# A change to a kernel

A Trainium2 kernel in Tile. Each change is traced through the code before it is run; then its result is given, and at the end why.

## The inputs

From the reference program:

~~~python
D_MODEL = 1024
BATCH = 1
SEQ = 256
DEPTH = 2
N_MIXERS = 4
PLE_DIM = 256
ALPHA = (2 * DEPTH) ** 0.25
BETA = (8 * DEPTH) ** -0.25
LN_EPS = 1e-5
RMS_EPS = 1e-6
FOX_HEADS = 16
FOX_HEAD_DIM = D_MODEL // FOX_HEADS
Q_BLOCK = 128
LRU_WIDTH = 1280
LRU_BLOCKS = 10
LRU_BLOCK_DIM = LRU_WIDTH // LRU_BLOCKS
LRU_CONV = 4
LRU_C = 8.0
CONF_KERNEL = 31
GDN_HEADS = 8
GDN_HEAD_DIM = D_MODEL // GDN_HEADS
GDN_CONV = 4
GDN_CHUNK = 64
D_FF = 2816
N_EXPERTS = 8
TOP_K = 2
D_EXPERT = 3584
MOE_BLOCK = 256
N_FOX = len(range(0, DEPTH, N_MIXERS))
N_LRU = len(range(1, DEPTH, N_MIXERS))
N_CONV = len(range(2, DEPTH, N_MIXERS))
N_GDN = len(range(3, DEPTH, N_MIXERS))
N_DENSE = len(range(0, DEPTH, 2))
N_MOE = len(range(1, DEPTH, 2))
kernel_name = "hybrid_fox_rglru_conformer_gdn_moe_trunk"
~~~

The reference program's inputs, by name, type and shape:

~~~text
x: float32 [1, 256, 1024]
p: float32 [2, 1, 256, 256]
ln_mix_g: float32 [2, 1024]
ln_mix_b: float32 [2, 1024]
ln_ffn_g: float32 [2, 1024]
ln_ffn_b: float32 [2, 1024]
ple_w: float32 [2, 256, 1024]
ple_gate_w: float32 [2, 1024, 1024]
fox_w_in: float32 [1, 1024, 3088]
fox_b_f: float32 [1, 16]
fox_w_out: float32 [1, 1024, 1024]
lru_w_in: float32 [1, 1024, 2560]
lru_conv_w: float32 [1, 4, 1280]
lru_conv_b: float32 [1, 1280]
lru_w_a: float32 [1, 10, 128, 128]
lru_b_a: float32 [1, 1280]
lru_w_x: float32 [1, 10, 128, 128]
lru_b_x: float32 [1, 1280]
lru_lambda: float32 [1, 1280]
lru_w_out: float32 [1, 1280, 1024]
cv_w_in: float32 [0, 1024, 2048]
cv_b_in: float32 [0, 2048]
cv_dw_w: float32 [0, 31, 1024]
cv_dw_b: float32 [0, 1024]
cv_ln_g: float32 [0, 1024]
cv_ln_b: float32 [0, 1024]
cv_w_out: float32 [0, 1024, 1024]
cv_b_out: float32 [0, 1024]
gdn_w_in: float32 [0, 1024, 4112]
gdn_conv_w: float32 [0, 4, 3072]
gdn_a_log: float32 [0, 8]
gdn_dt_bias: float32 [0, 8]
gdn_norm_g: float32 [0, 128]
gdn_w_out: float32 [0, 1024, 1024]
ffn_w_gu: float32 [1, 1024, 5632]
ffn_w_down: float32 [1, 2816, 1024]
moe_w_router: float32 [1, 1024, 8]
moe_b_router: float32 [1, 8]
moe_w_gu: float32 [1, 8, 1024, 7168]
moe_w_down: float32 [1, 8, 3584, 1024]
~~~

## The kernel

This version passes the check below. Parts that the changes do not touch are left out, as marked.

~~~python
from contextlib import ExitStack
import concourse.bass as bass
import concourse.tile as tile
from concourse import mybir
from concourse._compat import with_exitstack
F32 = mybir.dt.float32
F32R = mybir.dt.float32r
BF16 = mybir.dt.bfloat16
I32 = mybir.dt.int32
U32 = mybir.dt.uint32
AF = mybir.ActivationFunctionType
ALU = mybir.AluOpType
AX = mybir.AxisListType
PSUM = bass.MemoryType.PSUM
P = 128
S = 256
NT = S // P
D = 1024
KD = D // P
ALPHA = 4 ** 0.25
LN_EPS = 1e-5
HEADS = 16
DH = 64
D_FF = 2816
PLE = 256
LRU_W = 1280
LRU_B = LRU_W // P
N_EXP = 8
D_EXP = 3584
# ... lines 30 to 38 stand in the diff
    def __init__(self, nc, pool):
# ... lines 40 to 45 stand in the diff
        i = len(self.raws)
        src, _, loads = self.todo[i]
        if self.pool2 is not None and i % (N_RAW + N_RAW2) >= N_RAW:
            raw = self.pool2.tile(list(src.shape), F32, tag="raw2", name=f"raw{i}", bufs=N_RAW2)
        else:
            raw = self.pool.tile(list(src.shape), F32, tag="raw", name=f"raw{i}", bufs=N_RAW)
        step = src.shape[1] // loads
        for q in range(loads):
            self.nc.sync.dma_start(raw[:, q * step:(q + 1) * step, :], src[:, q * step:(q + 1) * step, :])
        self.raws.append(raw)
    def _split_one(self):
        nc, n = self.nc, len(self.parts)
        i, q = divmod(n, 2)
        raw, (src, lo_engine, _) = self.raws[i], self.todo[i]
        half = src.shape[1] // 2
        shape = [P, half, src.shape[2]]
        hi = self.pool.tile(shape, F32R, tag="whi", name=f"whi{n}", bufs=N_PIECE)
        lo = self.pool.tile(shape, F32R, tag="wlo", name=f"wlo{n}", bufs=N_PIECE)
        piece = raw[:, q * half:(q + 1) * half, :]
        nc.scalar.copy(hi, piece)
        lo_engine.tensor_sub(lo, piece, hi.bitcast(F32))
        self.parts.append((hi, lo))
        if q:
            self.raws[i] = None
# ... lines 70 to 78 stand in the diff
        i = 2 * self.used
        halves = self.parts[i], self.parts[i + 1]
        self.parts[i] = self.parts[i + 1] = None
        half = self.todo[self.used][0].shape[1] // 2
        self.used += 1
        def w(k):
            hi, lo = halves[k // half]
            return hi[:, k % half, :], lo[:, k % half, :]
        return w
@with_exitstack
def hybrid_trunk_kernel(ctx: ExitStack, tc: tile.TileContext, x, p, ln_mix_g, ln_mix_b, ln_ffn_g, ln_ffn_b,
                        ple_w, ple_gate_w, fox_w_in, fox_b_f, fox_w_out, lru_w_in, lru_conv_w, lru_conv_b,
                        lru_w_a, lru_b_a, lru_w_x, lru_b_x, lru_lambda, lru_w_out, ffn_w_gu, ffn_w_down,
                        moe_w_router, moe_b_router, moe_w_gu, moe_w_down, out):
    nc = tc.nc
    V, A, T, G = nc.vector, nc.scalar, nc.tensor, nc.gpsimd
    consts = ctx.enter_context(tc.tile_pool(name="consts", bufs=1))
    keep = ctx.enter_context(tc.tile_pool(name="keep", bufs=1))
    wpool = ctx.enter_context(tc.tile_pool(name="wpool", bufs=1))
    ps = ctx.enter_context(tc.tile_pool(name="ps", bufs=1, space=PSUM))
    dense = ExitStack()
    act = dense.enter_context(tc.tile_pool(name="act", bufs=1))
    uid = [0]
    def nm(s):
        uid[0] += 1
        return f"{s}_{uid[0]}"
    def bank(tag):
        return ps.tile([P, 512], F32, tag=tag, name=nm(tag), bufs={"acc": 4, "mm": 2, "tr": 2}[tag])
    def slab(shape, dt=F32):
        return act.tile(shape, dt, tag="slab", name=nm("slab"), bufs=N_SLAB)
    def x_tile():
        return keep.tile([P, D], F32, tag="x", name=nm("x"), bufs=4)
    HALF = [slice(0, 512), slice(512, 1024)]
    TOK = [slice(0, P), slice(P, 2 * P)]
    ws = Stream(nc, wpool)
# ... lines 114 to 117 left out
    def moe_cols(e, up, j, h):
        c = up * D_EXP + 512 * j
        return moe_w_gu[0, e][512 * h:512 * (h + 1), c:c + 512].rearrange("(k p) n -> p k n", p=P)
    def add_ple(i, lo=None):
        ws.add(rows(ple_w[i], 0), lo)
    def add_gate(i):
        for c in range(4):
            ws.add(cols(ple_gate_w[i], 256 * c))
    for g in range(2):
        for part in range(3):
            for c in range(2):
                ws.add(cols(fox_w_in[0], part * D + g * 512 + c * 256), loads=1 if g + part + c else 2)
    for c in range(4):
        ws.add(rows(fox_w_out[0], 256 * c))
    add_ple(0, G)
    NJ = D_FF // 256
    for j in range(NJ):
        ws.add(cols(ffn_w_gu[0], 256 * j), None if j else G)
        ws.add(cols(ffn_w_gu[0], D_FF + 256 * j))
        if 0 < j < NJ - 1:
            ws.add(rows(ffn_w_down[0], 256 * (j - 1)))
    for j in (NJ - 2, NJ - 1):
        ws.add(rows(ffn_w_down[0], 256 * j))
    add_gate(0)
    for j in range(5):
        ws.add(cols(lru_w_in[0], LRU_W + 256 * j))
    for j in range(5):
        ws.add(cols(lru_w_in[0], 256 * j))
    for j in range(5):
        ws.add(rows(lru_w_out[0], 256 * j))
    LAST = N_EXP * NG
    def new_pair(s):
        return 0 < s < LAST and s % (2 * NG) == 0
    def add_gu(s, up):
        if s < LAST:
            ws.add(moe_cols(s // NG, up, s % NG, 0), None if s + up else G)
            ws.add(moe_cols(s // NG, up, s % NG, 1), None if s + up else G)
    def add_down(s):
        if s:
# ... lines 157 to 162 stand in the diff
            add_down(s)
        else:
# ... lines 165 to 172 stand in the diff
        t = x_tile()
# ... lines 174 to 180 stand in the diff
    G.iota(diff_i, pattern=[[1, P]], base=0, channel_multiplier=-1)
    ident = consts.tile([P, P], F32, name="ident")
    V.tensor_scalar(ident, diff_i, 0.0, None, op0=ALU.is_equal)
    ident_r = consts.tile([P, P], F32R, name="ident_r")
# ... lines 185 to 191 stand in the diff
    V.tensor_scalar(before, diff_i, 0.0, None, op0=ALU.is_gt)
    ones_b = consts.tile([P, P], BF16, name="ones_b")
    V.memset(ones_b, 1.0)
    maskc = consts.tile([P, P], BF16, name="maskc")
    V.tensor_scalar(maskc, diff_i, 0.0, NEG, op0=ALU.is_gt, op1=ALU.mult)
    slot_i = consts.tile([P, P], I32, name="slot_i")
    G.iota(slot_i, pattern=[[1, P]], base=0, channel_multiplier=0)
    slots = consts.tile([P, P], F32, name="slots")
# ... lines 200 to 218 stand in the diff
        T.matmul(o, ll, rh, start=False, stop=last)
    def tok_cols(o, xT, w, tb, k0=0, nk=KD, first=True, last=True):
        for k in range(nk):
# ... lines 222 to 237 stand in the diff
                        first and q == 0 and k == 0, last and q == n_p - 1 and k == 1)
    ln_gb = {}
    def load_ln(key, g, b):
        ts = []
        for v in (g, b):
            t = keep.tile([P, D], F32, tag="lngb", name=nm("lngb"), bufs=2)
            nc.sync.dma_start(t, v.rearrange("(o d) -> o d", o=1).broadcast_to([P, D]))
            ts.append(t)
        ln_gb[key] = ts
    def norm_stats(t, n, st):
        V.bn_stats(st[:, n, :], t[:, HALF[n]])
    def norm_apply(t, st, key):
        g, b = ln_gb[key]
        mv = keep.tile([P, 2], F32, tag="lnmv", name=nm("lnmv"), bufs=2)
# ... lines 252 to 262 stand in the diff
        t, st = x_tile(), new_stats()
# ... lines 264 to 271 stand in the diff
            t = keep.tile([P, PLE], F32, tag="praw", name=nm("praw"), bufs=2)
            nc.sync.dma_start(t, p[i, 0, TOK[tb], :])
            ts.append(t)
        return ts
    def p_transpose(ts):
        b = bank("tr")
        for tb in range(NT):
            for k in range(2):
                T.transpose(b[:, k * S + tb * P:k * S + (tb + 1) * P], ts[tb][:, k * P:(k + 1) * P], ident)
        hi = keep.tile([P, 2, S], F32R, tag="pTh", name=nm("pTh"), bufs=1)
        lo = keep.tile([P, 2, S], F32R, tag="pTl", name=nm("pTl"), bufs=1)
        bv = b.rearrange("p (k t) -> p k t", k=2)
        A.copy(hi, bv)
        V.tensor_sub(lo, bv, hi.bitcast(F32))
        return hi, lo
    def ple_proj(pT, new):
        ph, pl = pT
        w = ws.take()
        r = []
        for tb in range(NT):
            t = new()
            for n in range(2):
                b = bank("mm")
                for k in range(2):
                    hi, lo = w(k)
                    mm3(b, ph[:, k, TOK[tb]], pl[:, k, TOK[tb]], hi[:, HALF[n]], lo[:, HALF[n]], k == 0, k == 1)
# ... lines 298 to 311 stand in the diff
                done(tb, n)
    def log1p_exp_neg(z, shape, name):
        def t_(s):
            return consts.tile(shape, F32, name=f"{name}_{s}")
        e, d, q, q2, s = t_("e"), t_("d"), t_("q"), t_("q2"), t_("s")
        V.scalar_tensor_tensor(e, z, -1.0, z, op0=ALU.mult, op1=ALU.min)
        A.activation(e, e, AF.Exp)
# ... lines 319 to 321 left out
        V.tensor_mul(q2, q, q)
        V.tensor_scalar(s, q2, 2.0 / 15, 2.0 / 13, op0=ALU.mult, op1=ALU.add)
        for c in (11, 9, 7, 5, 3, 1):
            V.tensor_mul(s, s, q2)
            V.tensor_scalar_add(s, s, 2.0 / c)
        V.tensor_mul(s, s, q)
# ... lines 328 to 334 stand in the diff
    V.tensor_sub(wf_l, wf_raw, wf_h.bitcast(F32))
    fps = bank("tr")
# ... lines 337 to 343 stand in the diff
    for tb in range(NT):
        T.transpose(fzv[:, tb, :], fzT[:, TOK[tb]], ident[:HEADS, :HEADS])
    fz = consts.tile([P, NT, HEADS], F32, name="fz")
    V.tensor_copy(fz, fzv)
    l1 = log1p_exp_neg(fz, [P, NT, HEADS], "lf")
    logf = consts.tile([P, NT, HEADS], F32, name="logf")
    V.scalar_tensor_tensor(logf, fz, 0.0, l1, op0=ALU.min, op1=ALU.subtract)
# ... lines 351 to 358 stand in the diff
    ap = att.enter_context(tc.tile_pool(name="att", bufs=1))
    def in_proj(g):
        qk = {"q": [], "k": []}
        for which, crow, src in (("q", 64, cT), ("k", 65, ncT)):
            for c in range(2):
                t = slab([P, 4, S])
                G.memset(t[64:128, :, :], 0.0)
                G.memset(t[64:66, :, :], 1.0)
                h0 = g * 8 + c * 4
                nc.sync.dma_start(t[crow:crow + 1, :, :], src[h0:h0 + 4, :])
                w = ws.take()
                tv = t.rearrange("p (t two) s -> p t two s", two=2)
                b = bank("mm")
                bv = b.rearrange("p (t s) -> p t s", t=2)
                for u in range(2):
                    feat_cols(bv[:, u, :], xT, w, u)
                for two in range(2):
                    src_ps = bv[two * 64:(two + 1) * 64, :, :]
                    if which == "q":
                        A.mul(tv[0:64, :, two, :], src_ps, DH ** -0.5)
                    else:
                        V.tensor_copy(tv[0:64, :, two, :], src_ps)
                qk[which].append(t)
        vt = slab([P, NT, 512])
        w0, w1 = ws.take(), ws.take()
        for tb in range(NT):
            b = bank("mm")
            tok_cols(b[:, 0:256], xT, w0, tb)
            tok_cols(b[:, 256:512], xT, w1, tb)
            A.copy(vt[:, tb, :], b)
        return qk["q"], qk["k"], vt
    def attend(g, qs, ks, vt, oT):
        for tb in range(NT):
            nk = tb + 1
            hp = 4 // nk
            kw = nk * P
# ... lines 395 to 397 left out
            for h0 in range(0, 8, hp):
                if h0 % 4 == 0:
                    obs.append(bank("acc"))
                b = bank("mm")
                bv = b.rearrange("p (h s) -> p h s", h=hp)
                for h in range(hp):
                    hh = h0 + h
                    T.matmul(bv[:, h, :], qs[hh // 4][:, hh % 4, TOK[tb]], ks[hh // 4][:, hh % 4, 0:kw],
                             start=True, stop=False)
                    T.matmul(bv[:, h, kw - P:], ident_b, maskc, start=False, stop=True)
                V.tensor_reduce(nmx[:, h0:h0 + hp], bv, axis=AX.X, op=ALU.max, negate=True)
                pr = ap.tile([P, hp, kw], F32, tag="pr", name=nm("pr"), bufs=3)
                for h in range(hp):
                    A.activation(pr[:, h, :], bv[:, h, :], AF.Exp, bias=nmx[:, h0 + h:h0 + h + 1],
                                 accum_out=ssum[:, h0 + h:h0 + h + 1])
                pb = bank("tr")
                pv = pb.rearrange("p (h k q) -> p h k q", h=hp, k=nk)
                for h in range(hp):
                    for k in range(nk):
                        T.transpose(pv[:, h, k, :], pr[:, h, k * P:(k + 1) * P], ident)
                prT = ap.tile([P, hp, nk, P], F32, tag="prT", name=nm("prT"), bufs=3)
                V.tensor_copy(prT, pv)
                for h in range(hp):
                    hh = h0 + h
                    pair = (hh // 2) * P
                    for k in range(nk):
                        T.matmul(obs[-1][:, (hh % 4) * P:(hh % 4 + 1) * P], prT[:, h, k, :], vt[:, k, pair:pair + P],
# ... lines 425 to 431 stand in the diff
                obv = ob.rearrange("p (a two d) -> p a two d", two=2, d=DH)
                for two in range(2):
                    src = obv.rearrange("p (q w) two d -> p q w two d", w=2)[:, :, two, two, :]
                    V.tensor_mul(ov[:, 2 * q:2 * q + 2, two, :], src,
                                 rv[:, 2 * q:2 * q + 2, two, None].to_broadcast([P, 2, DH]))
            transposed(lambda k: o[:, k * P:(k + 1) * P], tb, oT[g])
    oT = new_xT()
    qkv = in_proj(0)
    p0 = p_load(0)
    load_ln("mix0", ln_mix_g[0], ln_mix_b[0])
    pT = p_transpose(p0)
# ... lines 443 to 445 left out
    att.close()
    def half_parts(yT, c, w):
        hi, lo = yT[c // 2]
        k = 2 * (c % 2)
        return hi[:, k:k + 2, :], lo[:, k:k + 2, :], w
    def accumulators():
        return [[bank("acc") for _ in range(2)] for _ in range(NT)]
    accs = accumulators()
    for c in range(2):
# ... lines 455 to 468 stand in the diff
    chan = consts.tile([80, P], F32, name="chan")
    nc.sync.dma_start(chan[0:40, :], lru_conv_w[0].rearrange("k (c p) -> (k c) p", p=P))
    for n, v in enumerate((lru_conv_b, lru_b_a, lru_b_x, lru_lambda)):
        nc.sync.dma_start(chan[40 + 10 * n:50 + 10 * n, :], v[0].rearrange("(c p) -> c p", p=P))
    wr_raw = consts.tile([P, KD, N_EXP], F32, name="wr_raw")
    nc.sync.dma_start(wr_raw, moe_w_router[0].rearrange("(k p) n -> p k n", p=P))
    br_b = consts.tile([P, N_EXP], F32, name="br_b")
    nc.sync.dma_start(br_b, moe_b_router.broadcast_to([P, N_EXP]))
    wax = []
    for c in range(0, LRU_B, 4):
        n = min(4, LRU_B - c)
        t = slab([P, 2, 4, P])
        for k, w in enumerate((lru_w_a, lru_w_x)):
            nc.sync.dma_start(t[:, k, 0:n, :], w[0][c:c + n].rearrange("n i j -> i n j"))
        wax.append(t)
    ff = ExitStack()
    fp = ff.enter_context(tc.tile_pool(name="ff", bufs=1))
    accs = accumulators()
    def ff_up(j):
        wg, wu = ws.take(), ws.take()
        hh = fp.tile([P, 2, S], F32R, tag="hh", name=nm("hh"), bufs=3)
        hl = fp.tile([P, 2, S], F32R, tag="hl", name=nm("hl"), bufs=3)
        for c in range(2):
# ... lines 492 to 498 stand in the diff
            V.tensor_sub(hl[:, c, :], sl, hh[:, c, :].bitcast(F32))
        return hh, hl
    held = ff_up(0)
    for j in range(1, NJ):
        h_new = ff_up(j)
        if j < NJ - 1:
            part = (*held, ws.take())
            for tb in range(NT):
                row_chunks(accs[tb], [part], tb, j == 1, False)
            held = h_new
    parts = [(*held, ws.take()), (*h_new, ws.take())]
    xT = new_xT()
# ... lines 511 to 517 stand in the diff
    b = bank("tr")
    T.transpose(b[:, 0:80], chan, ident[0:80, 0:80])
    ch = consts.tile([P, 80], F32, name="ch")
    V.tensor_copy(ch, b[:, 0:80])
# ... lines 522 to 528 stand in the diff
    V.tensor_add(sp8, sp8, l1)
    V.tensor_scalar_mul(sp8, sp8, -8.0)
    lru = ExitStack()
    lp = lru.enter_context(tc.tile_pool(name="lru", bufs=1))
    GRP = [range(0, 4), range(4, 8), range(8, 10)]
    def blocks():
        t = [slab([P, 4, S]) for _ in range(3)]
# ... lines 536 to 540 left out
    def gates(c):
        b = bank("tr")
        T.matmul(b[:, 0:S], wax[c // 4][:, 0, c % 4, :], us[c], start=True, stop=True)
        T.matmul(b[:, S:2 * S], wax[c // 4][:, 1, c % 4, :], us[c], start=True, stop=True)
        A.activation(rs_[c], b[:, 0:S], AF.Sigmoid, bias=ch[:, 50 + c:51 + c])
        sig.append(A.activation(is_[c], b[:, S:2 * S], AF.Sigmoid, bias=ch[:, 60 + c:61 + c]))
        G.tensor_mul(is_[c], is_[c], us[c])
# ... lines 548 to 579 stand in the diff
                    u, m = ut[q][:, 0:n, :], rt[q][:, 0:n, :]
# ... lines 581 to 587 stand in the diff
                    n = len(grp)
                    m = rt[q][:, 0:n, :]
                    sq_i = A.activation(m, m, AF.Sqrt)
                    V.tensor_mul(it[q][:, 0:n, :], it[q][:, 0:n, :], m)
# ... lines 592 to 601 stand in the diff
            A.activation(ge, gv, AF.Gelu_apprx_tanh)
        for t in range(2):
# ... lines 604 to 615 stand in the diff
    self32 = persist([P, NT, N_EXP], F32, "self32")
    wt = persist([P, NT, N_EXP], F32, "wt")
    posm = persist([P, NT, N_EXP], F32, "posm")
# ... lines 619 to 625 stand in the diff
                T.transpose(b[:, k * P:(k + 1) * P], x3[tb][:, h * 512 + k * P:h * 512 + (k + 1) * P], ident)
            (V.tensor_copy if h else A.copy)(x3T[:, 4 * h:4 * h + 4, :], b.rearrange("p (k t) -> p k t", k=4))
        def small(s, w=N_EXP, dt=F32):
            return consts.tile([P, w], dt, tag=s, name=nm(s), bufs=2)
        lgT_ps = bank("tr")
        for k in range(KD):
            T.matmul(lgT_ps[0:N_EXP, 0:P], wr_raw[:, k, :], x3T[:, k, :], start=k == 0, stop=k == KD - 1)
        lgT = consts.tile([N_EXP, P], F32, tag="lgT", name=nm("lgT"), bufs=2)
        V.tensor_copy(lgT, lgT_ps[0:N_EXP, 0:P])
        lg_ps = bank("tr")
        T.transpose(lg_ps[:, 0:N_EXP], lgT, ident[0:N_EXP, 0:N_EXP])
# ... lines 637 to 648 left out
        if tb:
            T.matmul(o, ones_b, sel[:, 0, :], start=True, stop=False)
        T.matmul(o, before, sel[:, tb, :], start=tb == 0, stop=True)
        V.scalar_tensor_tensor(posm[:, tb, :], o, 1.0, self32[:, tb, :], op0=ALU.add, op1=ALU.mult)
        V.tensor_scalar_add(posm[:, tb, :], posm[:, tb, :], -1.0)
        def weights():
            w1, w2 = small("w1", 1), small("w2", 1)
            V.tensor_sub(w2, mx[:, 1:2], mx[:, 0:1])
            A.activation(w2, w2, AF.Exp)
            V.tensor_scalar_add(w1, w2, 1.0)
            V.reciprocal(w1, w1)
            V.tensor_mul(w2, w2, w1)
            V.tensor_scalar_mul(s1, s1, w1)
            V.scalar_tensor_tensor(wt[:, tb, :], s2, w2, s1, op0=ALU.mult, op1=ALU.add)
        return weights
    pos_ps = bank("mm")
# ... lines 665 to 676 stand in the diff
        A.copy(x3h[tb], x3[tb])
        (V if tb else G).tensor_sub(x3l[tb], x3[tb], x3h[tb].bitcast(F32))
    def gather(e0):
        oh = []
        for tb in range(NT):
            t = mp.tile([P, 2 * CAP], F32R, tag=f"oh{tb}", name=nm("oh"), bufs=1)
            for e in range(2):
                V.tensor_scalar(t[:, e * CAP:(e + 1) * CAP], slots, posm[:, tb, e0 + e:e0 + e + 1], None,
                                op0=ALU.is_equal)
            oh.append(t)
        xe = [(mp.tile([P, 4, S], F32R, tag="xe", name=nm("xe"), bufs=4),
               mp.tile([P, 4, S], F32R, tag="xe", name=nm("xe"), bufs=4)) for _ in range(2)]
        for d in range(KD):
            b = bank(("tr", "mm")[d % 2])
            for part, src in enumerate((x3h, x3l)):
                for tb in range(NT):
                    T.matmul(b[:, part * S:(part + 1) * S], src[tb][:, d * P:(d + 1) * P], oh[tb],
                             start=tb == 0, stop=tb == NT - 1)
            A.copy(xe[d // 4][0][:, d % 4, :], b[:, 0:S])
            V.tensor_copy(xe[d // 4][1][:, d % 4, :], b[:, S:2 * S])
        ohT = []
        for e in range(2):
            b = bank("tr")
            br = b.bitcast(F32R)
            for tb in range(NT):
                T.transpose(br[:, TOK[tb]], oh[tb][:, e * CAP:(e + 1) * CAP], ident_r)
            t = mp.tile([P, S], F32R, tag="ohT", name=nm("ohT"), bufs=4)
            A.copy(t, b[:, 0:S])
            ohT.append(t)
        return xe, ohT
    def moe_gu_half(o, xe, col, k0):
        tok_cols(o, xe, ws.take(), col, k0, 4, k0 == 0, k0 == 4)
    def moe_h_transpose(h):
        b = bank("tr")
        for k in range(4):
            T.transpose(b[:, k * P:(k + 1) * P], h[:, k * P:(k + 1) * P], ident)
        hT = mp.tile([P, 4, P], F32R, tag="hT", name=nm("hT"), bufs=1)
        hTl = mp.tile([P, 4, P], F32R, tag="hTl", name=nm("hTl"), bufs=1)
        bv = b.rearrange("p (k t) -> p k t", k=4)
        A.copy(hT, bv)
        V.tensor_sub(hTl, bv, hT.bitcast(F32))
        return hT, hTl
    def moe_down(y, hT, hTl, j):
        ch_ = [ws.take()]
        for c in range(2):
            for n in range(2):
                for k in range(2):
                    hi, lo = ch_[c](k)
                    mm3(y[n], hT[:, 2 * c + k, :], hTl[:, 2 * c + k, :], hi[:, HALF[n]], lo[:, HALF[n]],
                        j == 0 and c == 0 and k == 0, j == NG - 1 and c == 1 and k == 1)
# ... lines 727 to 748 stand in the diff
            V.tensor_scalar_add(pz, posm[:, tb, e:e + 1], -float(CAP))
            t = lt.tile([P, CAP], F32R, tag=f"oh{tb}", name=nm("oh"), bufs=1)
            V.tensor_scalar(t, slots, pz, None, op0=ALU.is_equal)
            oh.append(t)
        for d in range(KD):
            b = bank("mm")
            for n, src in enumerate((x3h, x3l)):
                for tb in range(NT):
                    T.matmul(b[:, 0:CAP], src[tb][:, d * P:(d + 1) * P], oh[tb],
                             start=n == 0 and tb == 0, stop=n == 1 and tb == NT - 1)
            V.tensor_copy(xe[:, d * CAP:(d + 1) * CAP], b[:, 0:CAP])
        V.memset(y, 0.0)
        for j in range(NG):
            gu = []
            for up in range(2):
# ... lines 764 to 808 stand in the diff
    for tb in range(NT):
        t = x_tile()
        A.mul(t, x3[tb], ALPHA)
        acc.append(t)
    cnt_ps = pos_ps[0:1, 32:32 + N_EXP]
    for tb in range(NT):
        T.matmul(cnt_ps, ones_b[:, 0:1], sel[:, tb, :], start=tb == 0, stop=tb == NT - 1)
    V.tensor_copy(cnt[:, 0:N_EXP], cnt_ps)
    V.tensor_reduce(cnt[:, N_EXP:N_EXP + 1], cnt_ps, axis=AX.X, op=ALU.max)
    h = hT = y = None
    for s in range(LAST + 1):
        e, j = divmod(s, NG)
        pe, pj = divmod(s - 1, NG)
# ... lines 822 to 824 left out
        if pj == 0:
            y = [bank("acc") for _ in range(2)]
        def down():
            hT = moe_h_transpose(h)
            return hT
        if new_pair(s):
            pairs[e // 2] = gather(e)
            hT = moe_h_transpose(h)
            moe_down(y, *hT, pj)
        if s < LAST:
            xe = pairs[e // 2][0]
            gb = bank("mm")
            moe_gu_half(gb, xe, e % 2, 0)
        if s and not new_pair(s):
            hT = moe_h_transpose(h)
        if s < LAST:
            moe_gu_half(gb, xe, e % 2, 4)
            sl = mp.tile([P, 512], F32, tag="sl", name=nm("sl"), bufs=2)
            A.activation(sl, gb, AF.Silu)
# ... lines 844 to 850 stand in the diff
            moe_gu_half(ub, xe, e % 2, 4)
# ... lines 852 to 860 stand in the diff
        st = new_stats()
        for n in range(2):
            norm_stats(acc[tb], n, st)
        norm_apply(acc[tb], st, "ffn1")
# ... lines 865 to 871 stand in the diff
        "lru_lambda", "lru_w_out", "ffn_w_gu", "ffn_w_down", "moe_w_router", "moe_b_router", "moe_w_gu",
        "moe_w_down"]
_OUTS = [((1, S, D), "float32")]
def kernel(**inputs):
    import numpy as _np
    import concourse.bacc as _bacc
# ... lines 878 to 882 left out
    for name in _INS:
        a = _np.ascontiguousarray(inputs[name])
        arrays[f"in_{name}_dram"] = a
        args.append(nc.dram_tensor(f"in_{name}_dram", a.shape, _mybir.dt.from_np(a.dtype), kind="ExternalInput").ap())
    for i, (shape, dtype) in enumerate(_OUTS):
        dt = _mybir.dt.from_np(_np.dtype(dtype))
        args.append(nc.dram_tensor(f"out_{i}_dram", shape, dt, kind="ExternalOutput").ap())
# ... lines 890 to 894 left out
~~~

## The check

Each version is built for the chip and then run in the instruction-level simulator with its race detector on. The run must end, and the outputs must be finite and agree with the reference within bounds. A version can fail by a data race, a semaphore race, a deadlock, NaN or inf, wrong values, a read of memory that it has not written, or a refusal by the build. The simulator fills memory that was never written with NaN and refuses most reads of bytes that still belong to an earlier tile. Tile gives a tile its slot at its first write; tiles of one tag take their slots in the order in which the code first writes them, while other ready work may be reordered; a deadlock over slots is found when the kernel is built.

## Change 1, to the kernel above

~~~diff
--- before.py
+++ after.py
@@ -30,9 +30,9 @@
 NG = D_EXP // 512
 CAP = 128
 NEG = -1.0e30
-N_RAW = 4
-N_RAW2 = 2
-N_PIECE = 6
+N_RAW = 5
+N_RAW2 = 4
+N_PIECE = 5
 N_SLAB = 16
 LATE_STEP = (N_EXP - 2) * NG + 4
 class Stream:
@@ -40,6 +40,7 @@
         self.nc, self.pool, self.pool2 = nc, pool, None
         self.todo, self.raws, self.parts = [], [], []
         self.used = 0
+        self.limit = None
     def add(self, src, lo=None, loads=1):
         self.todo.append((src, lo or self.nc.vector, loads))
     def _load_one(self):
@@ -70,9 +71,12 @@
     def ahead(self):
         n = len(self.todo)
         ring = N_RAW + (N_RAW2 if self.pool2 is not None else 0)
-        while len(self.raws) < min(n, self.used + N_PIECE // 2 + ring):
+        while len(self.raws) < min(n, self.used + (N_PIECE + 1) // 2 + ring):
             self._load_one()
-        while len(self.parts) < min(2 * n, 2 * self.used + N_PIECE):
+        upto = min(2 * n, 2 * self.used + max(N_PIECE, 2))
+        if self.limit is not None:
+            upto = min(upto, max(self.limit, 2 * self.used + 2))
+        while len(self.parts) < upto:
             self._split_one()
     def take(self):
         self.ahead()
@@ -157,6 +161,7 @@
             e, j = divmod(s - 1, NG)
             ws.add(rows(moe_w_down[0, e], 512 * j))
             ws.add(rows(moe_w_down[0, e], 512 * j + 256))
+    add_ple(1, G)
     for s in range(LAST + 1):
         if not new_pair(s):
             add_gu(s, 0)
@@ -165,8 +170,6 @@
             add_down(s)
             add_gu(s, 0)
         add_gu(s, 1)
-        if s == LAST - 3:
-            add_ple(1)
     add_gate(1)
     xcur = []
     for tb in range(NT):
@@ -174,7 +177,7 @@
         nc.sync.dma_start(t, x[0, TOK[tb], :])
         xcur.append(t)
     wf_raw = consts.tile([P, KD, HEADS], F32, name="wf_raw")
-    A.dma_start(wf_raw, fox_w_in[0][:, 3 * D:].rearrange("(k p) n -> p k n", p=P))
+    nc.sync.dma_start(wf_raw, fox_w_in[0][:, 3 * D:].rearrange("(k p) n -> p k n", p=P))
     bf = consts.tile([HEADS, 1], F32, name="bf")
     A.dma_start(bf, fox_b_f.rearrange("o h -> h o"))
     diff_i = consts.tile([P, P], I32, name="diff_i")
@@ -185,7 +188,9 @@
     V.tensor_scalar(ident_r, diff_i, 0.0, None, op0=ALU.is_equal)
     ident_b = consts.tile([P, P], BF16, name="ident_b")
     V.tensor_scalar(ident_b, diff_i, 0.0, None, op0=ALU.is_equal)
-    triu_ones = consts.tile([P, 2 * P], F32, name="triu_ones")
+    fox = x_tile()
+    triu_ones, fzT, cT, ncT = (fox[:, S * i:S * (i + 1)] for i in range(4))
+    fzT, cT, ncT = fzT[0:HEADS, :], cT[0:HEADS, :], ncT[0:HEADS, :]
     V.memset(triu_ones, 1.0)
     V.tensor_scalar(triu_ones[:, 0:P], diff_i, 0.0, None, op0=ALU.is_ge)
     before = consts.tile([P, P], BF16, name="before")
@@ -200,19 +205,26 @@
     V.tensor_copy(slots, slot_i)
     nhalf = consts.tile([P, 1], F32, name="nhalf")
     G.memset(nhalf, -0.5)
+    def splits_after(*ins):
+        with ExitStack() as st:
+            for i in ins:
+                st.enter_context(tc.issue_after(i.ins))
+            ws.limit = None
+            ws.ahead()
     def transposed(get, tb, dst):
         b = bank("tr")
         for k in range(4):
             T.transpose(b[:, k * P:(k + 1) * P], get(k), ident)
         bv = b.rearrange("p (k t) -> p k t", k=4)
         hi, lo = dst
-        A.copy(hi[:, :, TOK[tb]], bv)
-        V.tensor_sub(lo[:, :, TOK[tb]], bv, hi[:, :, TOK[tb]].bitcast(F32))
+        return (A.copy(hi[:, :, TOK[tb]], bv),
+                V.tensor_sub(lo[:, :, TOK[tb]], bv, hi[:, :, TOK[tb]].bitcast(F32)))
     def new_xT():
         return [(slab([P, 4, S], F32R), slab([P, 4, S], F32R)) for _ in range(2)]
     def x_transpose(xt, tb, dst, half=None):
         for h in range(2) if half is None else (half,):
-            transposed(lambda k: xt[:, h * 512 + k * P:h * 512 + (k + 1) * P], tb, dst[h])
+            ins = transposed(lambda k: xt[:, h * 512 + k * P:h * 512 + (k + 1) * P], tb, dst[h])
+        return ins
     def mm3(o, lh, ll, rh, rl, first, last):
         T.matmul(o, lh, rh, start=first, stop=False)
         T.matmul(o, lh, rl, start=False, stop=False)
@@ -222,16 +234,17 @@
             xh, xl = xT[(k0 + k) // 4]
             kk = (k0 + k) % 4
             mm3(o, xh[:, kk, TOK[tb]], xl[:, kk, TOK[tb]], *w(k), first and k == 0, last and k == nk - 1)
-    def feat_cols(o, xT, w, c):
+    def feat_cols(o, xT, w, c, k0=0, nk=KD, first=True, last=True):
         sl = slice(c * P, (c + 1) * P)
-        for k in range(KD):
+        for k in range(k0, k0 + nk):
             xh, xl = xT[k // 4]
             hi, lo = w(k)
-            mm3(o, hi[:, sl], lo[:, sl], xh[:, k % 4, :], xl[:, k % 4, :], k == 0, k == KD - 1)
+            mm3(o, hi[:, sl], lo[:, sl], xh[:, k % 4, :], xl[:, k % 4, :],
+                first and k == k0, last and k == k0 + nk - 1)
     def row_chunks(accs, parts, tb, first, last):
         n_p = len(parts)
-        for n in range(2):
-            for q, (yh, yl, w) in enumerate(parts):
+        for q, (yh, yl, w) in enumerate(parts):
+            for n in range(2):
                 for k in range(2):
                     hi, lo = w(k)
                     mm3(accs[n], yh[:, k, TOK[tb]], yl[:, k, TOK[tb]], hi[:, HALF[n]], lo[:, HALF[n]],
@@ -252,11 +265,12 @@
         V.bn_aggr(mv, st)
         rstd = keep.tile([P, 1], F32, tag="lnrs", name=nm("lnrs"), bufs=2)
         G.tensor_scalar_add(rstd, mv[:, 1:2], LN_EPS)
-        G.tensor_tensor(rstd, rstd, nhalf, op=ALU.pow)
+        ins = G.tensor_tensor(rstd, rstd, nhalf, op=ALU.pow)
         for ns in HALF:
             V.scalar_tensor_tensor(t[:, ns], t[:, ns], mv[:, 0:1], g[:, ns], op0=ALU.subtract, op1=ALU.mult)
         for ns in HALF:
             V.scalar_tensor_tensor(t[:, ns], t[:, ns], rstd, b[:, ns], op0=ALU.mult, op1=ALU.add)
+        return ins
     def new_stats():
         return keep.tile([P, 2, 6], F32, tag="lnst", name=nm("lnst"), bufs=2)
     def residual_norm(accs, xt, key):
@@ -264,8 +278,7 @@
         for n in range(2):
             V.scalar_tensor_tensor(t[:, HALF[n]], xt[:, HALF[n]], ALPHA, accs[n], op0=ALU.mult, op1=ALU.add)
             norm_stats(t, n, st)
-        norm_apply(t, st, key)
-        return t
+        return t, norm_apply(t, st, key)
     def p_load(i):
         ts = []
         for tb in range(NT):
@@ -298,14 +311,14 @@
                 A.copy(t[:, HALF[n]], b)
             r.append(t)
         return r
-    def ple_gate(xs, xT, ple, done):
+    def ple_gate(xs, xT, ple, new_sg, done):
         for n in range(2):
             w0, w1 = ws.take(), ws.take()
             for tb in range(NT):
                 b = bank("mm")
                 tok_cols(b[:, 0:256], xT, w0, tb)
                 tok_cols(b[:, 256:512], xT, w1, tb)
-                sg = keep.tile([P, 512], F32, tag="sg", name=nm("sg"), bufs=2)
+                sg = new_sg()
                 A.activation(sg, b, AF.Sigmoid)
                 V.tensor_mul(sg, sg, ple[tb][:, HALF[n]])
                 V.tensor_add(xs[tb][:, HALF[n]], xs[tb][:, HALF[n]], sg)
@@ -328,7 +341,8 @@
         return s
     xT = new_xT()
     for tb in range(NT):
-        x_transpose(xcur[tb], tb, xT)
+        ins = x_transpose(xcur[tb], tb, xT)
+    splits_after(*ins)
     wf_h = consts.tile([P, KD, HEADS], F32R, name="wf_h")
     wf_l = consts.tile([P, KD, HEADS], F32R, name="wf_l")
     A.copy(wf_h, wf_raw)
@@ -337,7 +351,6 @@
     for k in range(KD):
         xh, xl = xT[k // 4]
         mm3(fps[:HEADS, 0:S], wf_h[:, k, :], wf_l[:, k, :], xh[:, k % 4, :], xl[:, k % 4, :], k == 0, k == KD - 1)
-    fzT = consts.tile([HEADS, S], F32, name="fzT")
     V.tensor_scalar(fzT, fps[:HEADS, 0:S], bf, None, op0=ALU.add)
     fz_ps = bank("tr")
     fzv = fz_ps[:, 0:NT * HEADS].rearrange("p (t h) -> p t h", t=NT)
@@ -351,8 +364,6 @@
     cb = bank("tr")
     T.matmul(cb[:HEADS, 0:S], logf[:, 0, :], triu_ones, start=True, stop=False)
     T.matmul(cb[:HEADS, P:S], logf[:, 1, :], triu_ones[:, 0:P], start=False, stop=True)
-    cT = consts.tile([HEADS, S], F32, name="cT")
-    ncT = consts.tile([HEADS, S], F32, name="ncT")
     V.tensor_copy(cT, cb[:HEADS, 0:S])
     A.mul(ncT, cb[:HEADS, 0:S], -1.0)
     att = ExitStack()
@@ -425,7 +436,7 @@
                                  start=k == 0, stop=k == nk - 1)
             rs = ap.tile([P, 8], F32, tag="rs", name=nm("rs"), bufs=2)
             V.reciprocal(rs, ssum)
-            o = ap.tile([P, 512], F32, tag="o", name=nm("o"), bufs=2)
+            o = keep.tile([P, 512], F32, tag="yh", name=nm("o"), bufs=2)
             ov = o.rearrange("p (q two d) -> p q two d", two=2, d=DH)
             rv = rs.rearrange("p (q two) -> p q two", two=2)
             for q, ob in enumerate(obs):
@@ -455,14 +466,17 @@
         part = half_parts(oT, c, ws.take())
         for tb in range(NT):
             row_chunks(accs[tb], [part], tb, c == 0, False)
+    ws.limit = 2 * ws.used + 5
     parts = [half_parts(oT, c, ws.take()) for c in (2, 3)]
     xT = new_xT()
     x1 = []
     for tb in range(NT):
         row_chunks(accs[tb], parts, tb, False, True)
-        x1.append(residual_norm(accs[tb], xcur[tb], "mix0"))
+        t, ins = residual_norm(accs[tb], xcur[tb], "mix0")
+        x1.append(t)
         if tb == 0:
             x_transpose(x1[0], 0, xT)
+    splits_after(ins)
     ple = ple_proj(pT, lambda: slab([P, D]))
     x_transpose(x1[1], 1, xT)
     load_ln("ffn0", ln_ffn_g[0], ln_ffn_b[0])
@@ -492,7 +506,7 @@
             b = bank("mm")
             feat_cols(b[:, 0:S], xT, wg, c)
             feat_cols(b[:, S:2 * S], xT, wu, c)
-            sl = fp.tile([P, S], F32, tag="sl", name=nm("sl"), bufs=3)
+            sl = keep.tile([P, S], F32, tag=("yh", "yl")[c], name=nm("sl"), bufs=2)
             A.activation(sl, b[:, 0:S], AF.Silu)
             V.tensor_mul(sl, sl, b[:, S:2 * S])
             A.copy(hh[:, c, :], sl)
@@ -511,7 +525,8 @@
     x2 = []
     for tb in range(NT):
         row_chunks(accs[tb], parts, tb, False, True)
-        x2.append(residual_norm(accs[tb], x1[tb], "ffn0"))
+        t, ins = residual_norm(accs[tb], x1[tb], "ffn0")
+        x2.append(t)
         x_transpose(x2[tb], tb, xT)
     ff.close()
     load_ln("mix1", ln_mix_g[1], ln_mix_b[1])
@@ -522,7 +537,7 @@
     lam = ch[:, 70:80]
     sp8 = consts.tile([P, LRU_B], F32, name="sp8")
     xT3 = new_xT()
-    ple_gate(x2, xT, ple, lambda tb, n: x_transpose(x2[tb], tb, xT3, n))
+    ple_gate(x2, xT, ple, lambda: slab([P, 512]), lambda tb, n: x_transpose(x2[tb], tb, xT3, n))
     xT = xT3
     l1 = log1p_exp_neg(lam, [P, LRU_B], "sp")
     V.tensor_scalar(sp8, lam, -1.0, 0.0, op0=ALU.mult, op1=ALU.max)
@@ -548,32 +563,36 @@
         V.tensor_scalar_mul(rs_[c], rs_[c], sp8[:, c:c + 1])
     for j in range(5):
         w = ws.take()
-        b = bank("mm")
-        bv = b.rearrange("p (t s) -> p t s", t=2)
-        for t in range(2):
-            feat_cols(bv[:, t, :], xT, w, t)
+        if j == 0:
+            bv = [bank("acc")[:, 0:S] for _ in range(2)]
+            for k0 in (0, 4):
+                for t in range(2):
+                    feat_cols(bv[t], xT, w, t, k0, 4, k0 == 0, k0 == 4)
+        else:
+            b = bank("mm")
+            bv = [b[:, 0:S], b[:, S:2 * S]]
+            for t in range(2):
+                feat_cols(bv[t], xT, w, t)
         for t in range(2):
             c = 2 * j + t
             u = us[c]
-            A.activation(u, bv[:, t, :], AF.Identity, bias=ch[:, 40 + c:41 + c], scale=ch[:, 30 + c:31 + c])
+            A.activation(u, bv[t], AF.Identity, bias=ch[:, 40 + c:41 + c], scale=ch[:, 30 + c:31 + c])
             for k in range(3):
                 sh = 3 - k
-                V.scalar_tensor_tensor(u[:, sh:], bv[:, t, 0:S - sh], ch[:, 10 * k + c:10 * k + c + 1], u[:, sh:],
+                V.scalar_tensor_tensor(u[:, sh:], bv[t][:, 0:S - sh], ch[:, 10 * k + c:10 * k + c + 1], u[:, sh:],
                                        op0=ALU.mult, op1=ALU.add)
-        if j > 1:
-            gates(2 * j - 4)
-            gates(2 * j - 3)
+        for c in {2: (0, 1), 3: (2, 3), 4: (4, 5, 6, 7)}.get(j, ()):
+            gates(c)
     gate_ps = []
-    for j, tag in enumerate(("mm", "mm", "tr", "tr", "mm")):
+    for j, tag in enumerate(("mm", "mm", "tr", "tr", "acc")):
         w = ws.take()
         b = bank(tag)
         for t in range(2):
             feat_cols(b[:, t * S:(t + 1) * S], xT, w, t)
         gate_ps.append(b)
-        if j < 2:
-            gates(2 * j + 6)
-            gates(2 * j + 7)
-        if j == 1:
+        if j == 0:
+            gates(8)
+            gates(9)
             with tc.issue_after(sig[-1].ins):
                 for q, grp in enumerate(GRP):
                     n = len(grp)
@@ -581,7 +600,7 @@
                     A.activation(u, m, AF.Exp)
                     sq = slab([P, 4, S])
                     th = A.activation(sq[:, 0:n, :], m, AF.Tanh, scale=-1.0)
-                    A.activation(m, u, AF.Square)
+                    G.tensor_mul(m, u, u)
                     V.scalar_tensor_tensor(m, m, 1.0, sq[:, 0:n, :], op0=ALU.add, op1=ALU.mult)
             with tc.issue_after(th.ins):
                 for q, grp in enumerate(GRP):
@@ -592,10 +611,11 @@
                     for c in grp:
                         V.tensor_tensor_scan(rs_[c], us[c], is_[c], 0.0, op0=ALU.mult, op1=ALU.add)
     accs = accumulators()
+    pT = p_transpose(p_load(1))
     parts = []
     for j in range(5):
-        yh = lp.tile([P, 2, S], F32R, tag="yh", name=nm("yh"), bufs=2)
-        yl = lp.tile([P, 2, S], F32R, tag="yl", name=nm("yl"), bufs=2)
+        yh = keep.tile([P, 2, S], F32R, tag="yh", name=nm("yh"), bufs=2)
+        yl = keep.tile([P, 2, S], F32R, tag="yl", name=nm("yl"), bufs=2)
         ge = lp.tile([P, 2, S], F32, tag="ge", name=nm("ge"), bufs=2)
         gv = gate_ps[j].rearrange("p (t s) -> p t s", t=2)
         with tc.issue_after(sq_i.ins):
@@ -604,12 +624,18 @@
             V.tensor_mul(ge[:, t, :], ge[:, t, :], rs_[2 * j + t])
         A.copy(yh, ge)
         V.tensor_sub(yl, ge, yh.bitcast(F32))
+        if j == 3:
+            ws.limit = 2 * ws.used + 5
         parts.append((yh, yl, ws.take()))
         if j < 3:
             for tb in range(NT):
                 row_chunks(accs[tb], parts, tb, j == 0, False)
             parts = []
     lru.close()
+    dense.close()
+    moe = ExitStack()
+    mp = moe.enter_context(tc.tile_pool(name="moe", bufs=1))
+    ws.pool2 = mp
     def persist(shape, dt, name):
         return consts.tile(shape, dt, name=name)
     sel = persist([P, NT, N_EXP], BF16, "sel")
@@ -619,7 +645,7 @@
     cnt = persist([1, N_EXP + 1], I32, "cnt")
     x3, acc = [], []
     def route(tb):
-        x3T = keep.tile([P, KD, P], F32, tag="x", name=nm("x3T"), bufs=4)
+        x3T = keep.tile([P, KD, P], F32, tag=("x", "lngb")[tb], name=nm("x3T"), bufs=(4, 2)[tb])
         for h in range(2):
             b = bank("tr")
             for k in range(4):
@@ -665,12 +691,12 @@
     wts = []
     for tb in range(NT):
         row_chunks(accs[tb], parts, tb, False, True)
-        x3.append(residual_norm(accs[tb], x2[tb], "mix1"))
+        t, ins = residual_norm(accs[tb], x2[tb], "mix1")
+        x3.append(t)
+        if tb:
+            splits_after(ins)
+            ple = ple_proj(pT, x_tile)
         wts.append(route(tb))
-    dense.close()
-    moe = ExitStack()
-    mp = moe.enter_context(tc.tile_pool(name="moe", bufs=1))
-    ws.pool2 = mp
     x3h = [mp.tile([P, D], F32R, name=f"x3h{tb}") for tb in range(NT)]
     x3l = [mp.tile([P, D], F32R, name=f"x3l{tb}") for tb in range(NT)]
     for tb in range(NT):
@@ -727,22 +753,24 @@
             if c == 0:
                 ch_.append(ws.take())
     def moe_split(y):
-        yh = mp.tile([P, D], F32R, tag="yh", name=nm("yh"), bufs=1)
-        yl = mp.tile([P, D], F32R, tag="yl", name=nm("yl"), bufs=1)
+        r = []
         for n in range(2):
-            A.copy(yh[:, HALF[n]], y[n])
-            V.tensor_sub(yl[:, HALF[n]], y[n], yh[:, HALF[n]].bitcast(F32))
-        return yh, yl
-    def moe_combine(e, ohT, yh, yl):
+            yh = keep.tile([P, 512], F32R, tag="yh", name=nm("yh"), bufs=2)
+            yl = keep.tile([P, 512], F32R, tag="yl", name=nm("yl"), bufs=2)
+            A.copy(yh, y[n])
+            V.tensor_sub(yl, y[n], yh.bitcast(F32))
+            r.append((yh, yl))
+        return r
+    def moe_combine(e, ohT, ys):
         for tb in range(NT):
-            for n in range(2):
+            for n, (yh, yl) in enumerate(ys):
                 b = bank("acc")
-                T.matmul(b, ohT[:, TOK[tb]], yl[:, HALF[n]], start=True, stop=False)
-                T.matmul(b, ohT[:, TOK[tb]], yh[:, HALF[n]], start=False, stop=True)
+                T.matmul(b, ohT[:, TOK[tb]], yl, start=True, stop=False)
+                T.matmul(b, ohT[:, TOK[tb]], yh, start=False, stop=True)
                 V.scalar_tensor_tensor(acc[tb][:, HALF[n]], b, wt[:, tb, e:e + 1], acc[tb][:, HALF[n]],
                                        op0=ALU.mult, op1=ALU.add)
     def late_expert(lt, big, e):
-        xe, y, w0, w1 = big
+        xe, y, w0, w1, h, hT = big
         oh = []
         for tb in range(NT):
             pz = lt.tile([P, 1], F32, tag="pz", name=nm("pz"), bufs=2)
@@ -764,45 +792,42 @@
                 b = bank("mm")
                 for k in range(KD):
                     w = (w0, w1)[k % 2]
-                    nc.sync.dma_start(w[:, HALF[0]], moe_cols(e, up, j, k // 4)[:, k % 4, :])
-                    T.matmul(b, xe[:, k * CAP:(k + 1) * CAP], w[:, HALF[0]], start=k == 0, stop=k == KD - 1)
+                    nc.sync.dma_start(w, moe_cols(e, up, j, k // 4)[:, k % 4, :])
+                    T.matmul(b, xe[:, k * CAP:(k + 1) * CAP], w, start=k == 0, stop=k == KD - 1)
                 gu.append(b)
-            h = lt.tile([P, 512], F32, tag="sl", name=nm("sl"), bufs=1)
             A.activation(h, gu[0], AF.Silu)
             V.tensor_mul(h, h, gu[1])
             b = bank("mm")
             for k in range(4):
                 T.transpose(b[:, k * P:(k + 1) * P], h[:, k * P:(k + 1) * P], ident)
-            hT = lt.tile([P, 4, P], F32, tag="hT", name=nm("hT"), bufs=1)
-            V.tensor_copy(hT, b.rearrange("p (k t) -> p k t", k=4))
+            V.tensor_copy(hT, b)
             for k in range(4):
-                w = (w0, w1)[k % 2]
-                nc.sync.dma_start(w, moe_w_down[0, e][(4 * j + k) * P:(4 * j + k + 1) * P, :])
-                for n in range(2):
+                for n, w in enumerate((w0, w1)):
+                    nc.sync.dma_start(w, moe_w_down[0, e][(4 * j + k) * P:(4 * j + k + 1) * P, HALF[n]])
                     b = bank("mm")
-                    T.matmul(b, hT[:, k, :], w[:, HALF[n]], start=True, stop=True)
+                    T.matmul(b, hT[:, k * P:(k + 1) * P], w, start=True, stop=True)
                     V.tensor_add(y[:, HALF[n]], y[:, HALF[n]], b)
         for tb in range(NT):
             b = bank("mm")
             T.transpose(b[:, 0:P], oh[tb].bitcast(F32), ident)
-            ohT = lt.tile([P, 4, P], F32, tag="hT", name=nm("ohT"), bufs=1)
-            V.tensor_copy(ohT[:, 0, :], b[:, 0:P])
+            V.tensor_copy(hT[:, 0:P], b[:, 0:P])
             for n in range(2):
                 b = bank("mm")
-                T.matmul(b, ohT[:, 0, :], y[:, HALF[n]], start=True, stop=True)
+                T.matmul(b, hT[:, 0:P], y[:, HALF[n]], start=True, stop=True)
                 V.scalar_tensor_tensor(acc[tb][:, HALF[n]], b, wt[:, tb, e:e + 1], acc[tb][:, HALF[n]],
                                        op0=ALU.mult, op1=ALU.add)
     def value(c):
         return nc.values_load(cnt[0:1, c:c + 1], min_val=0, max_val=S,
                               skip_runtime_bounds_check_because="an expert gets at most all tokens")
     def late_experts():
-        big = [x_tile(), x_tile()] + [keep.tile([P, D], F32, tag="lngb", name=nm("lngb"), bufs=2) for _ in range(2)]
+        big = [keep.tile([P, D], F32, tag="lngb", name=nm("late"), bufs=2) for _ in range(2)]
+        big += [keep.tile([P, 512], F32, tag=t, name=nm("late"), bufs=2) for t in ("yh", "yl")]
+        big += [mp.tile([P, 512], F32, tag="sl", name=nm("late"), bufs=2), mp.tile([P, 512], F32, tag="hT", name=nm("late"), bufs=1)]
         with tc.tile_pool(name="late", bufs=1) as lt:
             with tc.If(value(N_EXP) > CAP):
                 for e in range(N_EXP):
                     with tc.If(value(e) > CAP):
                         late_expert(lt, big, e)
-    p1 = p_load(1)
     pairs = {0: gather(0)}
     for w in wts:
         w()
@@ -844,7 +869,7 @@
         if s and not new_pair(s):
             moe_down(y, *hT, pj)
         if s and pj == NG - 1:
-            yh, yl = moe_split(y)
+            ys = moe_split(y)
         if s < LAST:
             ub = bank("mm")
             moe_gu_half(ub, xe, e % 2, 0)
@@ -852,9 +877,7 @@
             V.tensor_mul(sl, sl, ub)
             h = sl
         if s and pj == NG - 1:
-            moe_combine(pe, pairs[pe // 2][1][pe % 2], yh, yl)
-        if s == LAST - 3:
-            ple = ple_proj(p_transpose(p1), x_tile)
+            moe_combine(pe, pairs[pe // 2][1][pe % 2], ys)
     xT = [(mp.tile([P, 4, S], F32R, tag="xe", name=nm("xe"), bufs=4),
            mp.tile([P, 4, S], F32R, tag="xe", name=nm("xe"), bufs=4)) for _ in range(2)]
     for tb in range(NT):
@@ -865,7 +888,7 @@
         x_transpose(acc[tb], tb, xT)
     def store(tb, n):
         nc.sync.dma_start(out[0, TOK[tb], HALF[n]], acc[tb][:, HALF[n]])
-    ple_gate(acc, xT, ple, store)
+    ple_gate(acc, xT, ple, lambda: mp.tile([P, 512], F32, tag="sl", name=nm("sg"), bufs=2), store)
     moe.close()
 _INS = ["x", "p", "ln_mix_g", "ln_mix_b", "ln_ffn_g", "ln_ffn_b", "ple_w", "ple_gate_w", "fox_w_in", "fox_b_f",
         "fox_w_out", "lru_w_in", "lru_conv_w", "lru_conv_b", "lru_w_a", "lru_b_a", "lru_w_x", "lru_b_x",
~~~

### Trace

1. Hunks in order.
 - Constants: raw ring 4→5, raw2 2→4, piece ring 6→5 (`wpool` tags `raw`, `whi`, `wlo`; `raw2`).
 - `Stream`: new `limit`; `ahead` bounds change.
 - `add_ple(1, G)` moves before the MoE entries.
 - `wf_raw` load moves to the sync queue.
 - `triu_ones`, `fzT`, `cT`, `ncT` become slices of `fox = x_tile()` (tag `x`).
 - `splits_after`; `transposed`, `x_transpose`, `norm_apply` and `residual_norm` return instructions.
 - `feat_cols` takes a k range; `row_chunks` swaps the q and n loops.
 - `ple_gate` takes `new_sg`.
 - `o`, FFN `sl`, LRU `yh`/`yl` and MoE `yh`/`yl` share `keep` tags `yh`/`yl`, bufs 2.
 - LRU: j=0 uses two `acc` banks; gates are regrouped; `gate_ps[4]` moves from `mm` to `acc`; Square becomes a GpSimd multiply.
 - `p_transpose(p_load(1))` and `ple_proj(pT, x_tile)` move ahead of the MoE; `moe` opens earlier.
 - `x3T(1)` takes tag `lngb`.
 - `moe_split`, `moe_combine` and the late-expert buffers are reshaped.

2. Stream arithmetic. At used=0, `upto` = 5 parts, so raws 0 and 1 are whole and raw 2 is half split. `take` consumes parts 0 and 1, which exist. At used=1 parts run up to 7; parts 5 and 6 reuse the slots of parts 0 and 1, the pair already handed out. Raws are bounded by used + 3 + ring, and the highest raw any split needs is used + 2. With `limit = 2*used + 5` the bound is never below `2*used + 2`, so each take still gets its pair. Closed by `max(self.limit, 2 * self.used + 2)`.

3. Stream order. `add_ple(1, G)` follows the five `lru_w_out` entries and precedes the MoE ones. `ple_proj(pT, x_tile)` runs after all five `parts.append((yh, yl, ws.take()))` and before `gather` or any `moe_gu_half`. Order of adds and takes agrees.

4. `fox` slices. Are the bytes written before their reads? `V.memset(triu_ones, 1.0)` fills columns 0..255; `fzT` is written by `V.tensor_scalar(fzT, ...)`, `cT` by `V.tensor_copy`, `ncT` by `A.mul`. The ranges 0..255, 256..511, 512..767 and 768..1023 fill D=1024 exactly. No unwritten read.

5. `row_chunks` swap. With two parts, n=0 and n=1 write different banks `accs[n]`. The start flag is set only at q=0, k=0 of each bank, the stop at the last q and k=1. Interleaving two banks is harmless, since the Trainium skill's PSUM page says a `first_mm` clears only the bank that holds the output. `feat_cols` at LRU j=0 interleaves t=0 and t=1, but each has its own `acc` bank there, so neither start clears the other's sum. Closed by `bv = [bank("acc")[:, 0:S] for _ in range(2)]`.

6. GpSimd `G.tensor_mul(m, u, u)`: `u` and `m` are slices of SBUF slabs, so no PSUM operand reaches GpSimd. Legal.

7. `acc` banks in the LRU tail. `bank` gives `acc` bufs 4. The two conv banks of j=0 are released after the last `scalar_tensor_tensor` over `bv`. Then `gate_ps[4]` takes one `acc` bank, written by `feat_cols`. Its only printed reader is `A.activation(ge, gv, AF.Gelu_apprx_tanh)` at j=4. `accs = accumulators()` then wants four more. At j=0, tb=0 writes `accs[0][0]` and `accs[0][1]`; tb=1 writes `accs[1][0]` and then `accs[1][1]`. With `gate_ps[4]` that is a fifth live bank.

8. Can `gate_ps[4]` be freed before that write? Its gelu writes `ge` number 4, tag `ge`, bufs 2, so `ge` 2 must be released. `ge` 2 is read by `A.copy(yh, ge)` and `V.tensor_sub(yl, ge, ...)` at j=2. Those write `yh`/`yl` number 2, and the tag has bufs 2, so pair 0 must be free. Pair 0 is read by `row_chunks(accs[tb], parts, tb, j == 0, False)` for tb=0 and tb=1, and tb=1 includes the write of `accs[1][1]`. The ring closes: `accs[1][1]` → `gate_ps[4]` → `ge` 4 → `ge` 2 → `yh` 2 → `yh` 0 → the matmul into `accs[1][1]`. None of the accumulators is drained before j=4, because `residual_norm` comes after the loop. Before the change, `gate_ps[4]` sat in `mm` and waited only for `gate_ps[0]`. Reordering cannot help: every link is a data dependence or a slot.

9. `p_transpose` just before it needs a `tr` bank, while `gate_ps[2]` and `gate_ps[3]` hold both. `gate_ps[2]` needs `ge` 2, hence `ge` 0 released, which needs only `yh`/`yl` 0. That path stays clear of the accumulators.

10. Tag `x`, four slots. Early: `xcur` 0 and 1, `fox`, `x1[0]` make four; `x1[1]` follows the release of `fox`, last read in `in_proj(1)`. `x2` follows `xcur[0]` and `xcur[1]`. These fit.

11. Tag `x`, later. Writes go `x3[0]`, `x3T(0)`, `x3[1]`, then `ple[0]` and `ple[1]` inside `if tb:`. After `x3T(0)` is released, `x3[0]`, `x3[1]`, `ple[0]`, `ple[1]` hold all four. Next comes `t = x_tile()` with `A.mul(t, x3[tb], ALPHA)` for `acc[0]`. `x3[0]` cannot be released before this very multiply reads it, `x3[1]` waits for the next one, and both `ple` tiles live until `V.tensor_mul(sg, sg, ple[tb][:, HALF[n]])` in the final `ple_gate`, which works on `acc`. Could `acc` be written before `ple`? Tiles of one tag are first written in code order, and `ple` comes first. A second cycle. In the earlier version `ple_proj` ran at `LAST - 3`, when `x3` was gone.

12. Remaining places. `x3T(1)` in `lngb` waits for a `mix1` vector, freed once `norm_apply` of tb=1 has read it; `late_experts` then takes two `lngb` slots. Where `ffn1` is loaded is in left-out lines. MoE `yh`/`yl` need two slots each per expert, freed by `moe_combine`. The reshaped late buffers are 512 wide, as are their loads `HALF[n]` and `moe_cols(...)`.

13. Weighing. Two slot cycles stand, both independent of schedule: the `acc` bank cycle in the LRU output loop, met first, and the `x` cycle at `acc[0]`. Slot deadlocks are found at the build, before any value is computed. Nothing else found comes earlier. The forecast is a deadlock.

Verdict before the run: it deadlocks (chance of passing: 4 in 100).

### Result

The version deadlocked.

~~~text
DeadlockException: Deadlock detected!
Tile whi133_4627 (needed by I-4629, InstTensorCopy from kernel.py::66) is waiting for a slot of tag 'whi' of pool 'wpool' (bufs=5); all of that tag's slots are held by whi128_4446, whi129_4501, whi130_4505, whi131_4585, whi132_4589.
Tile ge_316_4721 (needed by I-4722, InstActivation from kernel.py::622) is waiting for a slot of tag 'ge' of pool 'lru' (bufs=2); all of that tag's slots are held by ge_310_4661, ge_313_4703.
Tile yh_308_4659 (needed by I-4665, InstTensorCopy from kernel.py::625) is waiting for a slot of tag 'yh' of pool 'keep' (bufs=2); all of that tag's slots are held by yh_302_4575, yh_305_4617.
Tile raw71_4583 (needed by I-4584, InstDMACopy from kernel.py::55) is waiting for a slot of tag 'raw' of pool 'wpool' (bufs=5); all of that tag's slots are held by raw66_4218, raw67_4322, raw68_4381, raw69_4440, raw70_4499.
Tile acc_296_4561 (needed by I-4611, InstMatmult from kernel.py::229) is waiting for a slot of tag 'acc' of pool 'ps' (bufs=4); all of that tag's slots are held by acc_292_4509, acc_293_4558, acc_294_4559, acc_295_4560.
If the tiles on a line above must be live at the same time, raise bufs= for their tag or give some of them another tag.
  line 913, in kernel: with _tile.TileContext(nc) as tc:
~~~

## Trying a fix

Steps 7 and 8 found it: acc_292 is `gate_ps[4]`, acc_293 to acc_296 the accumulators; ge_316, yh_308 and whi133 wait round that ring. The fifth gate needs a bank outside `acc`. Step 11's `x` cycle also needs mending: `acc` can scale `x3` in place.

~~~diff
--- before.py
+++ after.py
@@ -585,5 +585,5 @@
             gates(c)
     gate_ps = []
-    for j, tag in enumerate(("mm", "mm", "tr", "tr", "acc")):
+    for j, tag in enumerate(("mm", "mm", "tr", "tr", "mm")):
         w = ws.take()
         b = bank(tag)
@@ -833,7 +833,6 @@
         w()
     for tb in range(NT):
-        t = x_tile()
-        A.mul(t, x3[tb], ALPHA)
-        acc.append(t)
+        A.mul(x3[tb], x3[tb], ALPHA)
+        acc.append(x3[tb])
     cnt_ps = pos_ps[0:1, 32:32 + N_EXP]
     for tb in range(NT):
~~~

In `mm`, `gate_ps[4]` waits only for `gate_ps[0]`, which the gelu of j=0 frees, so four accumulators fit the four `acc` banks. Scaled in place, `x3` and `ple` fill the four `x` slots with no fifth. The printed plain reads of `x3` all come earlier in the code. No space is added. What stays open is a later fault in the reshaped MoE buffers or space total; a pass is the likelier outcome. Chance of passing: 77 in 100.

The patched version passed the check.

The run confirms the two edits together, in the simulator and not on a chip; neither hunk was tested alone. The patch cures the fault. "whi133 wait round that ring" is loose to the point of error: step 8's ring holds no weight slot, and whi133 waits behind it. Given up: the `acc` bank for `gate_ps[4]`, back in `mm`, and the separate `acc` tiles.

## Why change 1 failed

The rule is the check's own: tiles of a tag are first written in code order, each in a free slot, so when every holder of a full tag is released only after a use of that tag's next tile, that tile never gets a slot. Before the change the `ge` and `yh` rings were as deep, but `gate_ps[4]` sat in `mm`, outside the accumulators' tag, and its release held back no accumulator.

On a chip. The build stops while the instructions are being ordered, so no program exists and nothing reaches a chip.

The trace in hindsight. The forecast was right, with the reported cause. Steps 7 and 8 decided it, and they hold.

Step 11's second cycle follows from the code but is not named by the message, and no run tested it alone. The patched version does not have it, since `A.mul(x3[tb], x3[tb], ALPHA)` takes no new tile.

Step 12 leaves the `ffn1` load to left-out lines. The passing run shows that the patched version builds with those lines, not where the load stands.

To carry over. When a tile in PSUM or SBUF changes tag, count the live tiles of the new tag at the first writes of the group that follows in that tag, then follow the reader that frees the moved tile through every small ring it needs, to see whether it waits on that same group.
